# A change to a kernel

A Trainium2 kernel in raw Bass. Each change is traced through the code before it is run; then its result is given, and at the end why.

## The inputs

From the reference program:

~~~python
D_MODEL = 2048
BATCH = 1
SEQ = 512
DEPTH = 1
GLA_HEADS = 4
GLA_KEY_WIDTH = D_MODEL // 2
GLA_VAL_WIDTH = D_MODEL
GLA_DK = GLA_KEY_WIDTH // GLA_HEADS
GLA_DV = GLA_VAL_WIDTH // GLA_HEADS
GLA_GATE_RANK = 16
GLA_GATE_NORMALIZER = 16.0
GLA_CHUNK = 64
CONV_CHANNELS = D_MODEL
CONV_KERNEL = 31
PEER_HEADS = 8
PEER_N_KEYS = 128
PEER_N_EXPERTS = PEER_N_KEYS * PEER_N_KEYS
PEER_DKEY = 256
PEER_HALF = PEER_DKEY // 2
PEER_TOPK = 16
PEER_TOKEN_BLOCK = 128
EPS = 1e-6
IN_SIZES = (GLA_KEY_WIDTH, GLA_KEY_WIDTH, GLA_VAL_WIDTH, GLA_VAL_WIDTH,
            GLA_GATE_RANK, GLA_GATE_RANK, 2 * CONV_CHANNELS, D_MODEL, D_MODEL)
IN_WIDTH = 2 * GLA_KEY_WIDTH + 2 * GLA_VAL_WIDTH + 2 * GLA_GATE_RANK + 2 * CONV_CHANNELS + 2 * D_MODEL
kernel_name = "hybrid_gla_conformer_peer_encoder"
_drawn_inputs = setup_inputs
def setup_inputs(seed: int = 0) -> dict:
    key = jax.random.key(seed)
    ks = jax.random.split(key, 24)
    L, D = DEPTH, D_MODEL
    def nrm(k, shape, scale):
        return jax.random.normal(k, shape, jnp.float32) * scale
    return {
        "x": nrm(ks[0], (BATCH, SEQ, D), 1.0),
        "norm1_g": 1.0 + nrm(ks[1], (L, D), 0.02),
        "w_in": nrm(ks[2], (L, D, IN_WIDTH), D ** -0.5),
        "gla_gk_fwd_w": nrm(ks[3], (L, GLA_GATE_RANK, GLA_KEY_WIDTH), GLA_GATE_RANK ** -0.5),
        "gla_gk_fwd_b": nrm(ks[4], (L, GLA_KEY_WIDTH), 0.1),
        "gla_gk_bwd_w": nrm(ks[5], (L, GLA_GATE_RANK, GLA_KEY_WIDTH), GLA_GATE_RANK ** -0.5),
        "gla_gk_bwd_b": nrm(ks[6], (L, GLA_KEY_WIDTH), 0.1),
        "gla_onorm_g": 1.0 + nrm(ks[7], (L, GLA_HEADS, GLA_DV), 0.02),
        "gla_w_o": nrm(ks[8], (L, GLA_VAL_WIDTH, D), GLA_VAL_WIDTH ** -0.5),
        "conv_w": nrm(ks[9], (L, CONV_KERNEL, CONV_CHANNELS), CONV_KERNEL ** -0.5),
        "conv_b": nrm(ks[10], (L, CONV_CHANNELS), 0.01),
        "conv_ln_g": 1.0 + nrm(ks[11], (L, CONV_CHANNELS), 0.02),
        "conv_ln_b": nrm(ks[12], (L, CONV_CHANNELS), 0.01),
        "conv_w_pw2": nrm(ks[13], (L, CONV_CHANNELS, D), CONV_CHANNELS ** -0.5),
        "w_out": nrm(ks[14], (L, D, D), D ** -0.5),
        "norm2_g": 1.0 + nrm(ks[15], (L, D), 0.02),
        "peer_w_q": nrm(ks[16], (L, D, PEER_HEADS * PEER_DKEY), D ** -0.5),
        "peer_keys": nrm(ks[17], (L, PEER_HEADS, 2, PEER_N_KEYS, PEER_HALF), PEER_HALF ** -0.5),
        "peer_u": nrm(ks[18], (L, PEER_N_EXPERTS, D), D ** -0.5),
        "peer_v": nrm(ks[19], (L, PEER_N_EXPERTS, D), PEER_HEADS ** -0.5),
        "final_norm_g": 1.0 + nrm(ks[20], (D,), 0.02),
    }
def setup_inputs(seed=0):
    import zlib
    import numpy as np
    out = dict(_drawn_inputs(seed))
    spreads = {}
    factors = {'gla_gk_fwd_b': 3.084,
     'gla_gk_bwd_b': 3.06,
     'gla_onorm_g': 46.358,
     'conv_b': 4.042,
     'conv_ln_g': 40.974,
     'conv_ln_b': 80.518,
     'final_norm_g': 23.715,
     'norm2_g': 15.858}
    for name, (base, spread) in spreads.items():
        noise = np.random.default_rng([zlib.crc32(name.encode()), seed]).standard_normal(out[name].shape)
        drawn = base * np.exp(spread * noise) if base else spread * noise
        out[name] = __import__('jax').numpy.asarray(drawn.astype(out[name].dtype))
    for name, factor in factors.items():
        out[name] = (out[name] * factor).astype(out[name].dtype)
    return out
~~~

## The kernel

This version passes the check below. Parts that the changes do not touch are left out, as marked.

~~~python
import concourse.bass as bass
from concourse import mybir
from contextlib import ExitStack
import numpy as np
P = 128
F32 = mybir.dt.float32
U32 = mybir.dt.uint32
I32 = mybir.dt.int32
ALU = mybir.AluOpType
ACT = mybir.ActivationFunctionType
AX = mybir.AxisListType
D = 2048
T = 512
KT = D // P
NB = T // P
HEADS = 4
DK = 256
DV = 512
# ... lines 19 to 23 left out
PH = 8
NK = 128
# ... lines 26 to 38 left out
NB2 = NB - 2
# ... lines 40 to 43 left out
RING = 4
# ... lines 45 to 47 left out
(P1, P2, P5, P6, P3, P7, P4) = range(7)
# ... lines 49 to 51 left out
SUMS = 16
SB_GLU0 = HEADS * HEAD_TILES
# ... lines 54 to 72 left out
SIDE = 3 * PH
SLOTS = 4
WHOLE_UNITS = 2 * PH + 1
WHOLE = WHOLE_UNITS * TOP
STEPS = UNITS * TOP
BLOCK3 = SIDE * TOP
HALF = D // 2
ROW2 = HALF + D
EXPERTS = NK * NK
PITCH = EXPERTS
# ... lines 83 to 93 stand in the diff
IT_AT = (2, 5)
X1_AT = 89
GB_FIRST_AT = (7, 8)
GB_AT = 89
# ... lines 98 to 102 left out
NORM1_AT = 111
QUERY1_AT = 116
FIND_AT = 6
PAIR_UNIT = 2 * PH - 3
# ... lines 107 to 119 stand in the diff
COPY3_AT = TOP // 2
PARTS_AT = (1, 2, 4, 5, 7, 8, 9, 10)
EXP_AT = 11
GATE_OUT_AT = 12
SCORES_AT = 13
SUMS_AT, ROOTS_AT, SCALE_AT = 9, 12, 14
QUERY_FROM, QUERY_STEP = 4, 4
class Chain:
    def __init__(self, eng, sem):
        self.eng, self.sem, self.n = eng, sem, 0
    def enter(self):
        self.start = self.n
    def leave(self):
        self.wait()
        self.eng.sem_inc(self.sem, self.start - self.n)
# ... lines 135 to 138 left out
    def wait(self, but=0):
        self.eng.wait_ge(self.sem, self.n - but)
# ... lines 141 to 143 left out
def hold(eng, sem, value, passed):
    eng.wait_ge(sem, value)
    eng.sem_inc(passed, 1)
def hybrid_block(nc, x, x_t, col_rows, w_in, w_v, w_ga, w_gb, w_gk, gk_f_w, gk_b_w, w_o, w_oq, w_pw2, w_pwq, w_out, norm2_g, w_q,
                 keys, uv_tab, u2_tiles, uv2_tab, dots_tab, final_g, out):
    def piece(w, at):
        return w[bass.ds(at, 1)].rearrange("a p f -> p (a f)")
    ctx = ExitStack()
    with ctx:
# ... lines 153 to 170 left out
        RU, MG = YB, YB + 2 * SLOTS * D
        SG = MG + 4096
# ... lines 173 to 223 left out
        sum_sets = ((q_s1, q_s2, q_s4), (k_s1, k_s2, k_s4))
# ... lines 225 to 255 left out
        qh2 = view(arena_c, SG + 1200, 2, T2)
        junk_h = hT[:, :, 0:P]
        s_2 = view(arena_c, MG, 2, NB2, NK)
# ... lines 259 to 322 left out
        def v_part(n, first, count):
            at = D if n < WHOLE else HALF
            return slot_of(n)[:, at + first * 512:at + (first + count) * 512]
        def landed(n):
            if n < WHOLE:
                return uv_ready[n % SLOTS], 16 * (n // SLOTS + 1)
            s, turn = (n - WHOLE) % SLOTS2, (n - WHOLE) // SLOTS2 + 1
# ... lines 330 to 350 left out
        w_in_slot = [sem(f"w_slot{s}") for s in range(RING)]
        w_used = sem("w_used")
# ... lines 353 to 363 left out
        mm = sem("mm")
# ... lines 365 to 371 left out
        w_sum = sem("w_sum")
# ... lines 373 to 377 left out
        o_mm = sem("o_mm")
# ... lines 379 to 391 left out
        og0 = dict(mm=sem("og0_mm"), sig=sem("og0_sig"), used=sem("og0_used"))
        og1 = dict(mm=sem("og1_mm"), sig=sem("og1_sig"), used=sem("og1_used"))
# ... lines 394 to 402 left out
        out0 = dict(mm=sem("out0_mm"), free=sem("out0_free"))
        out1 = dict(mm=sem("out1_mm"), free=sem("out1_free"))
        out2 = dict(mm=sem("out2_mm"), free=sem("out2_free"))
# ... lines 406 to 418 left out
        s_free = sem("s_free")
# ... lines 420 to 457 left out
        def quarter_of(which, j, t):
            if which == 2:
                return v_tok[:, 2 * t:2 * t + 2, j * (DV // 2):(j + 1) * (DV // 2)]
            return (qT, kT)[which][:, j, token_half(t)]
        def in_bank(which, bank):
            if which == 2:
                return ps[bank][:].rearrange("p (b c) -> p b c", c=DV // 2)
# ... lines 465 to 468 left out
        def product_count(h, which, product):
            return h * PRODUCTS + (7 * which + product + 1)
        def weight_half(slot, first):
            return wring[:, slot * TILE + first * HALF_TILE:slot * TILE + (first + 1) * HALF_TILE]
        def weight_cols(slot, j):
            return w_quart(slot)[:, :, j * (DV // 2):(j + 1) * (DV // 2)]
        def reached(m, first, count):
            at = m * NB * NB + first
            return reach[:, at:at + (count - 1) * (NB + 1) + 1:NB + 1, :]
# ... lines 478 to 483 stand in the diff
            sp.dma_start(wgk, w_gk).then_inc(wgk_in, 16)
            for c in range(4):
                sp.dma_start(hT[:, 4 * c:4 * c + 4, :], x_t[:, 4 * c:4 * c + 4, :]).then_inc(x_in[c], 16)
            def load(n, i, per, src):
                hold(sp, w_used, i * per + (n + 1), sp_passed)
                sp.dma_start(slot_all(n), src).then_inc(w_in_slot[n % RING], 16)
            def loads(n, i, per, w, at, count):
                for m in range(count):
                    load(n + m, i, per, piece(w, at + m))
            with sp.Fori(0, HEADS) as h:
                loads(0, h, HEAD_TILES, w_in, h * 2 + WQ, 2)
                loads(2, h, HEAD_TILES, w_in, h * 2 + WK, 2)
                for n, quart in enumerate((0, 2, 1, 3)):
                    loads(4 + n, h, HEAD_TILES, w_v, h * 4 + quart, 1)
            def pair_loads(first, w_gate, o_gate, w_val, o_val):
                with sp.Fori(0, KT // 2) as i:
                    loads(first, i, 4, w_gate, i * 2 + o_gate, 2)
                    loads(first + 2, i, 4, w_val, i * 2 + o_val, 2)
            def row_loads(first, w, o):
                with sp.Fori(0, KT // 4) as i:
                    loads(first, i, 4, w, i * 4 + o, 4)
            pair_loads(SB_GLU0, w_in, WGATE, w_in, WGLU)
            row_loads(SB_OG0, w_in, WOG)
            def group_loads(first, w_gate, w_val):
                with sp.Fori(0, KT // 4) as i:
                    loads(first, i, 8, w_gate, i * 4, 4)
                    loads(first + 4, i, 8, w_val, i * 4, 4)
# ... lines 511 to 513 left out
            row_loads(SB_WQ0, w_q, 0)
            loads(SB_GLU1, 0, 4, w_in, WGATE, 2)
            loads(SB_GLU1 + 2, 0, 4, w_in, WGLU, 2)
            loads(SB_GB0, 0, 4, w_in, WGB, 4)
            with sp.Fori(0, 2) as i:
                for turn in range(2):
                    first = SB_OG1 + 10 * turn
                    loads(first, i, 20, w_in, i * 8 + (WOG + 4 * turn), 4)
                    loads(first + 4, i, 20, w_in, i * 4 + (WGB + 4 + 2 * turn), 2)
                    loads(first + 6, i, 20, w_in, i * 4 + (WGATE + 2 + 2 * turn), 2)
                    loads(first + 8, i, 20, w_in, i * 4 + (WGLU + 2 + 2 * turn), 2)
            with sp.Fori(0, 3) as j:
                for a in range(2):
                    loads(SB_MA1 + 4 * a, j, 12, w_in, j * 4 + (WGA + 2 * a), 2)
                    loads(SB_MA1 + 4 * a + 2, j, 12, w_o, j * 4 + 2 * a, 2)
                loads(SB_MA1 + 8, j, 12, w_in, j * 2 + (WGATE + 10), 2)
                loads(SB_MA1 + 10, j, 12, w_in, j * 2 + (WGLU + 10), 2)
            for a in range(2):
                loads(SB_MA1_LAST + 4 * a, 0, 8, w_in, WGA + 12 + 2 * a, 2)
                loads(SB_MA1_LAST + 4 * a + 2, 0, 8, w_o, 12 + 2 * a, 2)
            loads(SB_GB1, 0, 4, w_in, WGB + 12, 4)
            row_loads(SB_PW1, w_pw2, 0)
            row_loads(SB_OUT1, w_out, 0)
            row_loads(SB_WQ1, w_q, 0)
            pair_loads(SB_MA2, w_in, WGA, w_o, 0)
# ... lines 539 to 550 stand in the diff
            def last_half(half):
                return slice(half * (D // 2), (half + 1) * (D // 2))
            sp.wait_ge(fin_y, NB)
            sp.dma_start(out_d[NB - 1][:, last_half(0)], y_last[:, last_half(0)]).then_inc(out_done, 16)
            sp.wait_ge(fin_y_act, 2)
            sp.dma_start(out_d[NB - 1][:, last_half(1)], y_last[:, last_half(1)]).then_inc(out_done, 16)
            sp.wait_ge(out_done, 16 * (NB + 1))
        @block.gpsimd
        def _(pool):
            G = nc.gpsimd
            G.memset(ident[:], 0.0).then_inc(const_step, 1)
            pool.wait_ge(const_step, 1)
            G.affine_select(out=ident[:], in_=ident[:], compare_op=ALU.not_equal, fill=1.0, base=0,
                            pattern=[[-1, P]], channel_multiplier=1).then_inc(consts, 1)
            G.memset(ones_d, 1.0 / D).then_inc(consts, 1)
            G.memset(later, 1.0).then_inc(const_step, 1)
            pool.wait_ge(const_step, 2)
            G.affine_select(out=later, in_=later, compare_op=ALU.is_ge, fill=0.0, base=-1,
                            pattern=[[-1, P]], channel_multiplier=1).then_inc(consts, 1)
            G.memset(reset, 1.0).then_inc(const_step, 1)
            pool.wait_ge(const_step, 3)
            G.memset(reset.rearrange("p (c t) -> p c t", t=P)[:, :, 0:1], 0.0).then_inc(consts, 1)
            G.iota(iota_i, pattern=[[1, TOP]], base=0, channel_multiplier=0).then_inc(const_step, 1)
            pool.wait_ge(const_step, 4)
            G.tensor_copy(iota16[:], iota_i).then_inc(consts, 1)
            for b in range(NB2):
                G.iota(row_base_i[:, b:b + 1], pattern=[[1, 1]], base=b * P * PITCH, channel_multiplier=PITCH)\
# ... lines 578 to 615 stand in the diff
                pool.wait_ge(idx_ready, U + 1)
                for k in range(TOP):
                    n = U * TOP + k
                    pool.wait_ge(row_used, n + 1)
# ... lines 620 to 623 left out
            for n in range(2):
                pool.wait_ge(u_out[n], 16 * GROUPS // 2)
            for U in range(WHOLE_UNITS, UNITS):
                pool.wait_ge(idx_ready, U + 1)
                for k in range(TOP):
# ... lines 629 to 632 left out
                    if lies_over(n) >= WHOLE:
                        pool.wait_ge(sum_used, lies_over(n) - WHOLE + 1)
# ... lines 635 to 637 left out
        def _(act):
# ... lines 639 to 646 left out
            with act.Fori(0, HEADS) as h:
                act.dma_start(gkw[0:RANK, :], gk_f_w[0][:, bass.ds(h * DK, DK)]).then_inc(gkw_in, 16)
                act.dma_start(gkw[32:32 + RANK, :], gk_b_w[0][:, bass.ds(h * DK, DK)]).then_inc(gkw_in, 16)
                def copy_out(which, product, j, t):
                    act.wait_ge(mm, product_count(h, which, product))
                    A(quarter_of(which, j, t), in_bank(which, bank_of(which, product)), ACT.Copy, scale=SCALES[which])\
                        .then_inc(copied, 1)
                for which in range(2):
                    copy_out(which, P1, 0, 0)
                    copy_out(which, P5, 1, 1)
                for u in range(4):
# ... lines 658 to 666 left out
                    A(t_e, t_d, ACT.Exp, scale=1.0 / 16 if fwd else -1.0 / 16).then_inc(z_dec, 1)
                    A(dec[:, u, 0:3], dif[:, 0:3], ACT.Exp, scale=1.0 / 16).then_inc(z_dec, 1)
                    act.wait_ge(z_dec, h * 12 + (3 * u + 2))
                    A(t_d, t_d, ACT.Exp, scale=-1.0 / 16 if fwd else 1.0 / 16).then_inc(z_dec, 1)
# ... lines 671 to 677 stand in the diff
                for e in range(NB):
                    act.wait_ge(o_mm, h * 4 + (e + 1))
                    A(sq_o[:, e, :], ps[e][:], ACT.Square).then_inc(o_sum, 1)
# ... lines 681 to 684 left out
            def gates0(name, dst, w, base=0):
                p = pair[name]
                with act.Fori(0, KT // 4) as i:
# ... lines 688 to 694 left out
            def og0_silu(n):
                act.wait_ge(og0["mm"], n + 1)
# ... lines 697 to 737 left out
            def queries_out(hg, m, nb, qh):
                for c in range(2):
                    act.wait_ge(pq_mm, hg * 2 + (c + 1))
                    A(qh[:, c, 0:nb * P], ps[4 * m + c][:, 0:nb * P], ACT.Copy).then_inc(pq_ev, 1)
            def scores_out(hg, m, nb, scores, scale=1.0):
                for c in range(2):
                    act.wait_ge(s_mm, hg * 2 + (c + 1))
                    A(scores(c), ps[4 * m + 2 + c][:, 0:nb * NK].rearrange("p (b n) -> p b n", n=NK),
                      ACT.Copy, scale=scale).then_inc(s_ev, 1)
# ... lines 747 to 786 left out
            def og1_silu(j, s):
                for m in range(2):
                    act.wait_ge(og1["mm"], 4 * j + 2 * s + m + 1)
# ... lines 790 to 805 left out
            def beside(s):
# ... lines 807 to 854 left out
                if 0 <= s - QUERY1_AT < 2 * PH and (s - QUERY1_AT) % 2 == 0:
                    h = (s - QUERY1_AT) // 2
                    queries_out(PH + h, h % 2, 1, qh1)
                    scores_out(PH + h, h % 2, 1, lambda c: s_1[:, c, h:h + 1, :])
# ... lines 859 to 863 left out
                elif PH - 1 <= U < SIDE - 1 and U != PAIR_UNIT + 1 and k == EXP_AT:
                    exponentials(U + 1, 1, work_1 if U + 1 < 2 * PH else work_2)
                if s + 1 in M2_STEPS:
                    gates2(M2_STEPS.index(s + 1))
                if s == X2_AT:
# ... lines 869 to 871 left out
                if s == NORM2_AT:
# ... lines 873 to 877 left out
                if s == NORM2_AT + 1:
                    norm2_root(2)
                    norm2_root(3)
                if NORM2_AT + 3 <= s < NORM2_AT + 5:
                    norm2_out(s - NORM2_AT - 1)
# ... lines 883 to 893 stand in the diff
                    if s == first + SUMS_AT:
                        if first == BLOCK3:
                            gains_load()
# ... lines 897 to 910 left out
            def dots_out(g):
# ... lines 912 to 915 left out
                for b in range(NB2):
# ... lines 917 to 920 left out
            for s in range(2, STEPS):
                if s >= len(EARLY):
                    expert(s // TOP, s % TOP)
                if s >= WHOLE:
                    k = s % TOP
                    act.wait_ge(w_ready, s + 1)
                    if s - SLOTS >= WHOLE:
                        act.wait_ge(sum_used, s - SLOTS - WHOLE + 1)
# ... lines 929 to 947 left out
        def _(dve):
# ... lines 949 to 966 left out
            def add_squares(t, other, n=1):
                return V.tensor_tensor(sq_x[:, t:t + n, :], sq_x[:, t:t + n, :], sq_x[:, other:other + n, :], ALU.add)
# ... lines 969 to 976 left out
            V.tensor_scalar(rstd_x, ps[0][:], EPS, None, ALU.add).then_inc(n1_ms, 1)
# ... lines 978 to 986 left out
            V.tensor_tensor(h_1, lower[:, :, token_half(1)], lower[:, :, token_half(0)], ALU.subtract).then_inc(n1_done, 1)
            dve.wait_ge(n1_done, KT + 1)
            V.tensor_tensor(h_2, upper[:, :, token_half(1)], h_1, ALU.subtract).then_inc(n1_done, 1)
            V.tensor_tensor(h_3, upper[:, :, token_half(1)], lower[:, :, token_half(1)], ALU.subtract).then_inc(n1_done, 1)
            dve.wait_ge(n1_done, KT + 3)
            V.tensor_tensor(h_4, upper[:, :, token_half(0)], h_2, ALU.subtract).then_inc(n1_done, 1)
            for d in range(2):
# ... lines 994 to 1000 stand in the diff
                    V.scalar_tensor_tensor(quarter_of(which, *to), in_bank(which, bank_of(which, product)), SCALES[which],
                                           quarter_of(which, *other), ALU.mult, ALU.add).then_inc(summed, 1)
                    dve.wait_ge(summed, h * ADDS + (7 * which + n))
                def add_quarter(which, n, other, to, source):
# ... lines 1005 to 1022 stand in the diff
                    dve.wait_ge(z_exp, h * 8 + (2 * u + 1))
                    chain.step(V.tensor_scalar(t_l, ps[u][:], bias, 0.0, ALU.add, ALU.min))
                    dve.wait_ge(z_ln, h * 4 + (u + 1))
                    chain.step(V.tensor_tensor(t_l, t_l, t_abs, ALU.subtract))
                    chain.step(V.tensor_tensor_scan(t_b, reset, t_l, 0.0, ALU.mult, ALU.add))
                    b3 = t_b.rearrange("p (c t) -> p c t", t=P)
                    src = b3
                    if d:
                        chain.step(V.tensor_tensor(t_l, t_b, t_l, ALU.subtract))
                        src = t_l.rearrange("p (c t) -> p c t", t=P)
                    ref = src[:, :, REF]
                    chain.mark(V.tensor_tensor(t_d.rearrange("p (c t) -> p c t", t=P), src,
                                               src[:, :, REF:REF + 1].broadcast_to([P, NB, P]), ALU.subtract))
                    chain.step(V.tensor_tensor(dif, b3[:, :, P - 1], ref, ALU.subtract))
                    chain.step(V.tensor_tensor(dif[:, 0:3], dif[:, 0:3], src[:, 1:4, REF], ALU.add))
# ... lines 1038 to 1047 left out
                    for lag in (1, 2, 3):
# ... lines 1049 to 1055 left out
                            near = q_all[:, 0:n, :] if lag == 1 else reached(m, NB * (lag - 1), n)
                            step = dec[:, u, lag - 1:3]
                        ins = V.tensor_tensor(far, near, step.unsqueeze(2).broadcast_to([P, n, P]), ALU.mult)
                        if lag < 3:
# ... lines 1060 to 1070 stand in the diff
                    if e < NB - 1:
                        chain.step(ins)
                    else:
                        ins.then_inc(o_added, 1)
                dve.wait_ge(o_stat, h + 1)
                V.tensor_scalar(rstd_o, ps[6][:], float(D) / DV, EPS, ALU.mult, ALU.add).then_inc(o_ms, 1)
# ... lines 1077 to 1088 left out
            with dve.Fori(0, KT // 4) as i:
                chain.enter()
                for m in range(2):
# ... lines 1092 to 1098 left out
                    for r in range(TAPS):
                        for t in range(2):
# ... lines 1101 to 1103 left out
                            if r == 0:
                                ins = V.tensor_scalar(dst, upad0[:, t, 0:P], tap, cols[:, bass.ds(tile, 1), R_CB],
                                                      ALU.mult, ALU.add)
# ... lines 1107 to 1120 left out
            def add_tiles(first):
# ... lines 1122 to 1124 left out
                V.tensor_tensor(sq0[:, 0, :], sq0[:, 0, :], sq0[:, 1, :], ALU.add).then_inc(ln0["added"], 1)
            def merge0(n):
# ... lines 1127 to 1132 left out
                if n >= 4:
                    V.tensor_tensor(mg0[:, n - 4, :], tmp0, mg0[:, n - 4, :], ALU.add).then_inc(mg0_done, 1)
# ... lines 1135 to 1147 left out
            V.tensor_scalar(rstd0, ps[1][:, 0:P], EPS, None, ALU.add).then_inc(ln0["ms"], 1)
# ... lines 1149 to 1158 left out
            for g in range(4):
                dve.wait_ge(out0["mm"], g + 1)
                dst = x2[:, 4 * g:4 * g + 4, 0:P]
                V.tensor_tensor(dst, by_tile(ps[g % 2][:]), dst, ALU.add).then_inc(out0["free"], 1)
# ... lines 1163 to 1193 left out
            def topk_parts(first, count, nb, scores, w, place_in):
                vals, best, ee, es, idxf = w["vals"], w["best"], w["ee"], w["es"], w["idxf"]
                def halves(b):
# ... lines 1197 to 1200 left out
                    if b == nb - 1:
                        V.tensor_copy(idxf, w["idx_u"]).then_inc(s_free, count)
                        dve.wait_ge(s_free, first + count)
# ... lines 1204 to 1210 left out
                def places():
                    V.tensor_tensor(ee, best, best[:, :, 0:1].broadcast_to([P, nb, TOP]),
                                    ALU.subtract).then_inc(sm_in, count)
# ... lines 1214 to 1265 left out
            def add_row(n):
# ... lines 1267 to 1273 left out
                V.scalar_tensor_tensor(dst, by_tile(row), act_w[:, k:k + 1], dst, ALU.mult, ALU.add).then_inc(row_used, 1)
# ... lines 1275 to 1313 left out
            def mb1_merge(n):
# ... lines 1315 to 1324 left out
                V.tensor_tensor(dst, tmp1, dst, ALU.add).then_inc(mg1_done, 1)
            def merge2(n):
# ... lines 1327 to 1333 left out
                else:
                    chain.step(V.tensor_tensor(sigm2, val, sigm2, ALU.mult))
                    V.tensor_tensor(dst, sigm2, dst, ALU.add).then_inc(p["use"], 1)
            def beside(s):
# ... lines 1338 to 1346 left out
                if 0 <= s - XC_AT < 2:
# ... lines 1348 to 1350 left out
                    for g in range(4 * (s - XC_AT), 4 * (s - XC_AT) + 4):
                        dst = cv[:, 2 * g:2 * g + 2, P:T]
                        V.tensor_tensor(dst, dst, mean, ALU.subtract).then_inc(ln1["xc"], 1)
                if s == RSTD_AT:
                    dve.wait_ge(ln1["sq_used"], KT)
                    V.tensor_scalar(rstd1, ps[1][:, 0:T1], EPS, None, ALU.add).then_inc(ln1["ms"], 1)
# ... lines 1357 to 1370 left out
                if s in RES1_AT:
# ... lines 1372 to 1374 left out
                    dve.wait_ge(out1["mm"], g + 1)
                    dst = x2[:, 4 * g:4 * g + 4, P:2 * P]
                    V.tensor_tensor(dst, by_tile(ps[4 + g % 2][:]), dst, ALU.add).then_inc(out1["free"], 1)
# ... lines 1378 to 1384 left out
                if s in RES2_AT:
# ... lines 1386 to 1389 left out
                    for b in range(2):
                        dve.wait_ge(out2["mm"], 2 * g + b + 1)
                        dst = x2[:, 4 * g:4 * g + 4, (2 + b) * P:(3 + b) * P]
                        V.tensor_tensor(dst, by_tile(ps[2 * (g % 2) + b][:]), dst, ALU.add).then_inc(out2["free"], 1)
# ... lines 1394 to 1429 left out
            def close_block2():
                dve.wait_ge(sum_used, BLOCK3 - WHOLE)
# ... lines 1432 to 1447 left out
            for U in range(UNITS):
                topk = []
                head = U - (PH - 1)
# ... lines 1451 to 1486 left out
            for q in (2, 3):
                V.scalar_tensor_tensor(by_tile(sum_last[:, (q - 2) * 512:(q - 1) * 512]), by_tile(v_part(end, q, 1)),
                                       act_w[:, TOP - 1:TOP], x2[:, 4 * q:4 * q + 4, (NB - 1) * P:NB * P],
                                       ALU.mult, ALU.add).then_inc(fin_last, 1)
# ... lines 1491 to 1510 left out
        def _(pe):
# ... lines 1512 to 1519 left out
            def tile_ready(n, i=None, per=0):
                if i is None:
                    pe.wait_ge(w_in_slot[n % RING], 16 * (n // RING + 1))
                else:
                    pe.wait_ge(w_in_slot[n % RING], i * (16 // RING * per) + 16 * (n // RING + 1))
            pe.sem_inc(w_used, RING)
# ... lines 1526 to 1542 left out
            def project(slot, act_in, bank, lo=0, hi=T, at=0, normed=None):
                for k in range(KT):
# ... lines 1545 to 1548 left out
                    if k == 0:
                        last.then_inc(w_used, 1)
# ... lines 1551 to 1575 left out
            for h in range(HEADS):
                def half_product(weights, act_in, bank, n, normed=False):
# ... lines 1578 to 1584 left out
                    last.then_inc(mm, 1)
                    return first
                def v_product(weights, act_in, bank, n):
                    for b in range(2):
                        for k in range(KT // 2):
                            if b == 0 and k % QUART == 0 and n < 2:
                                tile_ready(4 + n + 2 * (k // QUART), h, HEAD_TILES)
                            elif b == 0 and k % QUART == 0 and n != P4:
                                pe.wait_ge(w_sum, h * SUMS + (8 + k + (n - 1)))
# ... lines 1594 to 1597 left out
                    last.then_inc(mm, 1)
# ... lines 1599 to 1603 left out
                def columns_wait(which, n):
                    if n in (P1, P4):
                        tile_ready(2 * which + n // P4, h, HEAD_TILES)
                    elif n != P2:
                        pe.wait_ge(w_sum, h * SUMS + (4 * which + n - 1))
                    if h == 0 and n >= 2 and n != P3:
                        pe.wait_ge(n1_done, KT + (1, 2, 0, 3, 4)[n - 2])
                    if n == P3:
# ... lines 1612 to 1614 left out
                    if n == P4:
# ... lines 1616 to 1626 left out
                def v_wait(n):
                    if n < 4:
                        added_by(1, (U2, C12, U3, C21)[n])
                    if n == P3:
# ... lines 1631 to 1633 left out
                    if n == P4:
                        copied_by(2, E5)
                first = seven(0, q_wait, (weight_half(0, 0), weight_half(0, 1), weight_half(1, 0), weight_half(1, 1)),
                              sum_sets[0], lambda *to: half_product(*to, normed=h == 0))
                if h:
                    first[P1].then_inc(w_used, 1)
                first[P4].then_inc(w_used, 1)
                first = seven(1, k_wait, (weight_half(2, 0), weight_half(2, 1), weight_half(3, 0), weight_half(3, 1)),
                              sum_sets[1], half_product)
                first[P4].then_inc(w_used, 2)
                pe.wait_ge(gkw_in, h * 32 + 32)
                pe.wait_ge(glow_done, 2)
                if h:
                    pe.wait_ge(ot_ev, h * 4)
                for u in range(4):
                    rank = slice(32 * (u // 2), 32 * (u // 2) + RANK)
                    M(ps[u][:], gkw[rank, (u % 2) * P:(u % 2) * P + P], glow[rank, :],
                      start=True, stop=True).then_inc(z_mm, 1)
                first = seven(2, v_wait, [[weight_cols(n, j), weight_cols(n + 2, j)] for n, j in
                                          ((0, 0), (1, 0), (0, 1), (1, 1))],
                              [[sum_sets[n][i].rearrange("p (k c) -> p k c", c=DV // 2) for n in range(2)]
                               for i in range(3)], v_product)
                first[P1].then_inc(w_used, 1)
                first[P4].then_inc(w_used, 3)
# ... lines 1658 to 1661 left out
                for e in range(NB):
# ... lines 1663 to 1667 left out
                    last.then_inc(o_mm, 1)
            heads_sum(HEADS - 1)
# ... lines 1670 to 1674 left out
            def pairs(name, first, val_in, lo, hi, base=0):
                p = pair[name]
                with pe.Fori(0, KT // 4) as i:
# ... lines 1678 to 1682 left out
            for n in range(8):
                if n == 4:
                    pe.wait_ge(pair["glu0"]["use"], 2 + 8)
                two_tiles(SB_OG0 + 2 * n, None, 0, hT, n, 0, P).then_inc(og0["mm"], 1)
# ... lines 1687 to 1689 left out
            def columns(first, i, per, tokens, bank):
                for s in range(4):
                    tile_ready(first + s, i, per)
                    for k in range(QUART):
# ... lines 1694 to 1696 left out
                        if k == 0:
                            last.then_inc(w_used, 1)
# ... lines 1699 to 1720 left out
            def project_out(i, first, lhs, nb, bank0, out, ready=None):
                for g in range(2):
                    for s in range(4):
# ... lines 1724 to 1726 left out
                        for k in range(QUART):
                            kk = s * QUART + k
                            for b in range(nb):
# ... lines 1730 to 1733 left out
                                if k == 0 and b == 0:
                                    last.then_inc(w_used, 1)
                                if kk == KT - 1:
                                    last.then_inc(out["mm"], 1)
# ... lines 1738 to 1756 left out
            def out0_group(g):
                for s in range(4):
# ... lines 1759 to 1761 left out
                    for k in range(QUART):
# ... lines 1763 to 1767 left out
                        if k == 0:
                            last.then_inc(w_used, 1)
                last.then_inc(out0["mm"], 1)
# ... lines 1771 to 1775 left out
            def first_query(c, lo, hi):
                for k in range(lo, hi):
# ... lines 1778 to 1780 left out
                    if k == (KT - 4 if c else 0):
                        last.then_inc(w_used, 1)
# ... lines 1783 to 1819 left out
            with pe.Fori(0, 2) as i:
                for turn in range(2):
                    first = SB_OG1 + 10 * turn
                    for n in range(4):
                        if n == 2:
                            pe.wait_ge(pair["mb1"]["sig"], i * 2 + (turn + 2))
                        pe.wait_ge(og1["used"], i * 8 + (4 * turn + n + 1))
                        tile_ready(first + n, i, 20)
                        project(first + n, hT, 4 + n, P, T).then_inc(og1["mm"], 1)
                    pe.wait_ge(og1["used"], i * 8 + (4 * turn + 4 + 1))
                    two_tiles(first + 4, i, 20, hT, 4, P, 2 * P).then_inc(pair["mb1"]["gate"], 1)
                    glu1(first + 6, i, 20, 1 + turn, i, 2)
                    pe.wait_ge(pair["mb1"]["sig"], i * 2 + (turn + 3))
# ... lines 1833 to 1874 left out
            with pe.Fori(0, 2) as i:
                project_out(i, SB_OUT2, lambda kk, b: mgT2[:, kk, b * P:b * P + P], NB2, 0, out2)
# ... lines 1877 to 1883 left out
            def dot_group(first, i, per, m, count):
                pe.wait_ge(u_ev, count)
                for t in range(2):
                    tile_ready(first + t, i, per)
                    for k in range(QUART):
                        kk = t * QUART + k
                        for b in range(NB2):
                            last = M(ps[4 + 2 * m + b][:], h2T2[:, kk, b * P:b * P + P], w_quart(first + t)[:, k, :],
                                     start=kk == 0, stop=kk == KT // 2 - 1)
                            if k == 0 and b == 0:
                                last.then_inc(w_used, 1)
                last.then_inc(u_mm, 1)
            def dot_groups(first, done, count):
                with pe.Fori(0, count // 2) as i:
                    for m in range(2):
                        dot_group(first + 2 * m, i, 4, m, i * 4 + (2 * done + 2 * m + 2))
            whole_query(2 * PH, SB_WQ2)
            head_scores(2 * PH, 0, NB2, qh2)
            whole_query(2 * PH + 1, SB_WQ2 + 2)
# ... lines 1903 to 1911 stand in the diff
                    M(ps[bank + q][:], ident[:], x2[:, 4 * q:4 * q + 4, b * P:b * P + P], start=True, stop=False)
            def sums(n):
                for q in range(2):
# ... lines 1915 to 1920 left out
            pe.wait_ge(u_ev, 4 + 2 * GROUPS)
            pe.wait_ge(row_used, SLOTS + WHOLE)
            residual(2, 4)
            for s in range(WHOLE, STEPS):
# ... lines 1925 to 1928 left out
                pe.wait_ge(diag1_ready, s - WHOLE + 1)
                sums(s)
                if U >= SIDE - 2:
                    continue
                tile = SB_WQ19 + 2 * (U - WHOLE_UNITS)
                first = (k - QUERY_FROM) * QUERY_STEP
                if 0 <= first < 2 * KT:
                    for step in range(first, first + QUERY_STEP):
# ... lines 1937 to 1941 left out
                        if kk == 0:
                            last.then_inc(w_used, 1)
                        if kk == KT - 1:
                            last.then_inc(pq_mm, 1)
                if k == SCORES_AT - 1:
# ... lines 1947 to 2003 left out
~~~

## The check

Each version is built for the chip and then run in the instruction-level simulator with its race detector on. The run must end, and the outputs must be finite and agree with the reference within bounds. A version can fail by a data race, a semaphore race, a deadlock, NaN or inf, wrong values, a read of memory that it has not written, or a refusal by the build. The simulator fills memory that was never written with NaN and refuses most reads of bytes that still belong to an earlier tile.

## Change 1, to the kernel above

~~~diff
--- before.py
+++ after.py
@@ -83,11 +83,9 @@
 SLOTS2 = 5
 AHEAD = 6
 GROUPS = EXPERTS // 512
-EARLY_GROUPS = 24
 SB_U2 = SB_WQ2 + 4
-SB_WQ18 = SB_U2 + 2 * EARLY_GROUPS
-SB_U2_REST = SB_WQ18 + 2
-SB_WQ19 = SB_U2_REST + 2 * (GROUPS - EARLY_GROUPS)
+SB_WQ18 = SB_U2 + 2 * GROUPS
+SB_WQ19 = SB_WQ18 + 2
 TURN_AT = (6, 20, 32, 43, 55, 64, 73, 82, 90)
 OG_AT = (4, 7)
 OG_AT_FIRST = (6, 9)
@@ -107,13 +105,14 @@
 FIRST_OF_PAIR, SECOND_OF_PAIR = (0, 3, 6), (7, 12, 13)
 EARLY = {0: 3, 1: 4, 2: 5, 3: 6}
 BEHIND_HEAD = {1: 2, 2: 4, 3: 5}
-M2_STEPS = tuple(P + 4 + 7 * n // 2 for n in range(16))
-X2_AT = P + 34
-RES2_AT = (P + 62, P + 65, P + 69, P + 72)
-NORM2_AT = P + 73
-QUERY2_AT = P + 82
-QUERY17_AT = P + 84
-DOTS_STEPS = tuple(P + 86 + 7 * g // 4 for g in range(GROUPS))
+M2_STEPS = tuple(P + 4 + 15 * n // 4 for n in range(16))
+X2_AT = P + 36
+RES2_AT = (P + 66, P + 69, P + 73, P + 76)
+NORM2_AT = P + 77
+QUERY2_AT = P + 86
+QUERY17_AT = P + 88
+QUERY18_AT = WHOLE
+DOTS_STEPS = tuple(P + 91 + 5 * g // 3 for g in range(GROUPS))
 assert DOTS_STEPS[-1] < WHOLE - 1
 COPY_AT = 11
 CLOSE_AT = BLOCK3 + 1
@@ -478,6 +477,28 @@
         def reach_flat(m, first, count):
             at = m * NB * NB + first
             return reach[:, at:at + count, :].rearrange("p b t -> p (b t)")
+        def weight_sums(eng, do, n, set_of, a11, a12, a21, a22):
+            s1, s2, s4 = set_of
+            do(s1, a21, a22, ALU.add).then_inc(w_sum, 1)
+            eng.wait_ge(w_sum, n + 1)
+            do(s2, s1, a11, ALU.subtract).then_inc(w_sum, 1)
+            eng.wait_ge(w_sum, n + 2)
+            do(s4, a12, s2, ALU.subtract).then_inc(w_sum, 1)
+            do(a21, a11, a21, ALU.subtract).then_inc(w_sum, 1)
+        def column_sums(eng, do, h, which):
+            slot = 2 * which
+            eng.wait_ge(w_in_slot[slot], 16 * (2 * h + 1))
+            eng.wait_ge(w_in_slot[slot + 1], 16 * (2 * h + 1))
+            weight_sums(eng, do, h * SUMS + 4 * which, sum_sets[which], weight_half(slot, 0), weight_half(slot, 1),
+                        weight_half(slot + 1, 0), weight_half(slot + 1, 1))
+        def value_sums(eng, do, h, chunk):
+            slot = 2 * chunk
+            eng.wait_ge(w_in_slot[slot], 16 * (2 * h + 2))
+            eng.wait_ge(w_in_slot[slot + 1], 16 * (2 * h + 2))
+            eng.wait_ge(mm, product_count(h, chunk, P3))
+            weight_sums(eng, do, h * SUMS + 8 + 4 * chunk,
+                        [a.rearrange("p (k c) -> p k c", c=DV // 2) for a in sum_sets[chunk]],
+                        weight_cols(slot, 0), weight_cols(slot + 1, 0), weight_cols(slot, 1), weight_cols(slot + 1, 1))
         @block.sync
         def _(sp):
             sp.dma_start(cols[:], col_rows).then_inc(cols_in, 16)
@@ -539,12 +560,9 @@
             pair_loads(SB_MB2, w_in, WGB, w_pw2, 0)
             row_loads(SB_OUT2, w_out, 0)
             loads(SB_WQ2, 0, 0, w_q, 0, 4)
-            with sp.Fori(0, EARLY_GROUPS // 2) as i:
+            with sp.Fori(0, GROUPS // 2) as i:
                 loads(SB_U2, i, 4, u2_tiles, i * 4, 4)
-            loads(SB_WQ18, 0, 0, w_q, 4, 2)
-            with sp.Fori(0, (GROUPS - EARLY_GROUPS) // 2) as i:
-                loads(SB_U2_REST, i, 4, u2_tiles, i * 4 + 2 * EARLY_GROUPS, 4)
-            loads(SB_WQ19, 0, 0, w_q, 6, 10)
+            loads(SB_WQ18, 0, 0, w_q, 4, 12)
             for b in range(NB - 1):
                 sp.wait_ge(fin_y, b + 1)
                 sp.dma_start(out_d[b], y_ready[b]).then_inc(out_done, 16)
@@ -578,38 +596,7 @@
                     .then_inc(const_step, 1)
             pool.wait_ge(const_step, 6)
             G.tensor_copy(row_base, row_base_i).then_inc(consts, 1)
-            def weight_sums(n, set_of, a11, a12, a21, a22):
-                s1, s2, s4 = set_of
-                G.tensor_tensor(s1, a21, a22, ALU.add).then_inc(w_sum, 1)
-                pool.wait_ge(w_sum, n + 1)
-                G.tensor_tensor(s2, s1, a11, ALU.subtract).then_inc(w_sum, 1)
-                pool.wait_ge(w_sum, n + 2)
-                G.tensor_tensor(s4, a12, s2, ALU.subtract).then_inc(w_sum, 1)
-                G.tensor_tensor(a21, a11, a21, ALU.subtract).then_inc(w_sum, 1)
-            def by_cols(a):
-                return a.rearrange("p (k c) -> p k c", c=DV // 2)
-            for h in range(HEADS):
-                turn = 2 * h + 1
-                for which in range(2):
-                    slot = 2 * which
-                    pool.wait_ge(w_in_slot[slot], 16 * turn)
-                    pool.wait_ge(w_in_slot[slot + 1], 16 * turn)
-                    if h:
-                        if which == 0:
-                            pool.wait_ge(mm, product_count(h - 1, 2, P3))
-                        else:
-                            pool.wait_ge(o_mm, h * 4)
-                    weight_sums(h * SUMS + 4 * which, sum_sets[which],
-                                weight_half(slot, 0), weight_half(slot, 1),
-                                weight_half(slot + 1, 0), weight_half(slot + 1, 1))
-                for chunk in range(2):
-                    slot = 2 * chunk
-                    pool.wait_ge(w_in_slot[slot], 16 * (turn + 1))
-                    pool.wait_ge(w_in_slot[slot + 1], 16 * (turn + 1))
-                    pool.wait_ge(mm, product_count(h, chunk, P3))
-                    weight_sums(h * SUMS + 8 + 4 * chunk, [by_cols(a) for a in sum_sets[chunk]],
-                                weight_cols(slot, 0), weight_cols(slot + 1, 0),
-                                weight_cols(slot, 1), weight_cols(slot + 1, 1))
+            column_sums(pool, G.tensor_tensor, 0, 0)
             def column(idx, m, k):
                 return bass.IndirectOffsetOnAxis(ap=idx[:, m, k:k + 1], axis=0)
             for U in range(WHOLE_UNITS):
@@ -671,7 +658,7 @@
                     act.wait_ge(z_qk, h * 4 + (u + 1))
                     if u == 2:
                         copy_out(2, P1, 0, 0)
-                copy_out(2, P5, 1, 1)
+                        copy_out(2, P5, 1, 1)
                 for j in range(NB):
                     act.wait_ge(sc_mm, h * 4 + (j + 1))
                     A(pair_w[:, j, :], ps[j][:], ACT.Copy).then_inc(sc_ev, 1)
@@ -883,11 +870,15 @@
                 if s == QUERY2_AT:
                     queries_out(2 * PH, 0, NB2, qh2)
                     scores_out(2 * PH, 0, NB2, lambda c: s_2[:, c])
-                if s == QUERY17_AT or (2 * PH <= U < SIDE - 2 and k == SCORES_AT - 1):
-                    queries_out(2 * PH + 1 if s == QUERY17_AT else U + 2, 0, NB2, qh2)
-                if 2 * PH - 1 <= U < SIDE - 2 and k == SCORES_AT:
-                    act.wait_ge(s_free, U + 2)
-                    scores_out(U + 2, 0, NB2, lambda c: s_2[:, c])
+                for head, at in ((2 * PH + 1, QUERY17_AT), (2 * PH + 2, QUERY18_AT)):
+                    if s == at:
+                        queries_out(head, 0, NB2, qh2)
+                if WHOLE_UNITS <= U < SIDE - 2 and k == SCORES_AT - 1:
+                    queries_out(U + 2, 0, NB2, qh2)
+                if s == QUERY18_AT or (2 * PH - 1 <= U < SIDE - 2 and U != 2 * PH and k == SCORES_AT):
+                    head = 2 * PH + 2 if s == QUERY18_AT else U + 2
+                    act.wait_ge(s_free, head)
+                    scores_out(head, 0, NB2, lambda c: s_2[:, c])
                 if s in DOTS_STEPS:
                     dots_out(DOTS_STEPS.index(s))
                 for blocks, first in (([0, 1], BLOCK3), ([2], BLOCK3 + 2 * TOP)):
@@ -994,7 +985,7 @@
                 rank = slice(32 * d, 32 * d + RANK)
                 V.tensor_tensor(glow[rank, :], ps[1][rank, :], rstd_x[rank, :], ALU.mult).then_inc(glow_done, 1)
             dve.wait_ge(consts, 6)
-            with dve.Fori(0, HEADS) as h:
+            for h in range(HEADS):
                 chain.enter()
                 def add_product(which, n, product, other, to):
                     dve.wait_ge(mm, product_count(h, which, product))
@@ -1005,18 +996,28 @@
                     V.tensor_tensor(quarter_of(which, *to), quarter_of(which, *source), quarter_of(which, *other), ALU.add)\
                         .then_inc(summed, 1)
                     dve.wait_ge(summed, h * ADDS + (7 * which + n))
-                def add_out(which):
+                def add_first(which):
                     dve.wait_ge(copied, h * COPIES + (2 * which + E1))
                     add_product(which, U2, P6, (0, 0), (1, 0))
                     add_product(which, C11, P2, (0, 0), (0, 0))
+                def add_rest(which):
                     dve.wait_ge(copied, h * COPIES + (2 * which + E5))
                     add_quarter(which, C12_PART, (1, 0), (0, 1), (1, 1))
                     add_product(which, C12, P3, (0, 1), (0, 1))
                     add_product(which, U3, P7, (1, 0), (1, 0))
                     add_quarter(which, C22, (1, 0), (1, 1), (1, 1))
                     add_product(which, C21, P4, (1, 0), (1, 0))
-                add_out(0)
-                add_out(1)
+                add_first(0)
+                if h:
+                    dve.wait_ge(o_mm, h * 4)
+                else:
+                    dve.wait_ge(w_sum, 4)
+                column_sums(dve, V.tensor_tensor, h, 1)
+                add_rest(0)
+                value_sums(dve, V.tensor_tensor, h, 0)
+                add_first(1)
+                add_rest(1)
+                value_sums(dve, V.tensor_tensor, h, 1)
                 for u in range(4):
                     d, m = u // 2, u % 2
                     bias = cols[:, bass.ds(h * MT + (8 * d + m), 1), R_GK]
@@ -1060,11 +1061,16 @@
                             chain.step(ins)
                         else:
                             ins.then_inc(z_reach, 1)
-                add_out(2)
+                    if u == 2:
+                        add_first(2)
+                add_rest(2)
                 for j in range(NB):
                     hold(dve, sc_ev, h * 4 + (j + 1), dve_passed)
                     V.copy_predicated(pair_w[:, j, j * P:j * P + P], later.bitcast(U32), ps[4 + j][:, 0:P])\
                         .then_inc(sc_done, 1)
+                if h < HEADS - 1:
+                    dve.wait_ge(mm, product_count(h, 2, P3))
+                    column_sums(dve, V.tensor_tensor, h + 1, 0)
                 for e in range(1, NB):
                     dve.wait_ge(o_sum, h * 4 + (e + 1))
                     ins = V.tensor_tensor(sq_o[:, 0, :], sq_o[:, 0, :], sq_o[:, e, :], ALU.add)
@@ -1903,9 +1909,8 @@
             for m in range(2):
                 dot_group(SB_U2 + 2 * m, None, 0, m, 2 + 2 * m)
             head_scores(2 * PH + 1, 0, NB2, qh2)
-            dot_groups(SB_U2 + 4, 2, EARLY_GROUPS - 2)
+            dot_groups(SB_U2 + 4, 2, GROUPS - 2)
             whole_query(2 * PH + 2, SB_WQ18)
-            dot_groups(SB_U2_REST, EARLY_GROUPS, GROUPS - EARLY_GROUPS)
             head_scores(2 * PH + 2, 0, NB2, qh2)
             def residual(b, bank):
                 for q in range(2):
~~~

### Trace

1. Hunks in order.
- Constants: `EARLY_GROUPS` and `SB_U2_REST` go; `SB_WQ18` follows all dot tiles.
- Step constants shift; `QUERY18_AT = WHOLE` (17·16 = 272, taking `TOP` as 16); `DOTS_STEPS` runs 219 to 270.
- New `weight_sums`, `column_sums`, `value_sums` take an engine; they touch `w_sum`, `w_in_slot`, `mm`, `sum_sets`, `wring`.
- SP: one loop of dot loads, then 12 `w_q` tiles.
- Pool: keeps only `column_sums(..., 0, 0)`.
- ACT: `copy_out(2, P5, 1, 1)` moves to the end of u == 2.
- ACT `beside`: head 18's queries and scores move to s = 272.
- DVE: head loop unrolled; `add_out` split; sums inserted; `add_first(2)` at the end of u == 2; next head's q sums.
- PE: dot groups joined; `whole_query(18)` follows them.

2. `w_sum` counts, `SUMS = 16`. Pool gives 1 to 4. DVE passes `wait_ge(w_sum, 4)`, then gives k sums 5 to 8, v chunk 0 9 to 12, chunk 1 13 to 16, q of head 1 17 to 20; head 3 ends at 64. The order matches n = 16h + 0, 4, 8, 12. Can increments from two engines mix? DVE adds none before 4, and Pool adds none after. On the old Pool the same numbering held. Inside `weight_sums`, s1 and s2 are waited before they are read. `do(a21, a11, a21)` follows the wait for s2, so s1's read of a21 is over. SBUF inputs at partition 0 are legal on DVE.

3. Waits removed with the Pool block. Slot waits `16 * turn` return as 16(2h+1) and 16(2h+2). `mm >= product_count(h-1, 2, P3)` returns before `column_sums(h + 1, 0)`; `o_mm >= h*4` returns before the k sums; `mm >= product_count(h, chunk, P3)` sits in `value_sums`. None is lost. PE reads of a21 come only at P7, after `w_sum` 4·which + 4; P1 reads a11, P2 reads a12 side data, P4 a22.

4. Cycle in the q and k products? Product order P1, P2, P5, P6, P3, P7, P4 is 0 to 6; `mm` for head 0: q 1 to 7, k 8 to 14, v 15 to 21. `add_first(0)` needs mm 4 and 2, which need `w_sum` 1 and 2 from Pool. The k sums need slots 2, 3 at 16: those loads wait `w_used >= 3, 4`, met by the initial `sem_inc(w_used, RING)`. `add_rest(0)` needs mm 5 to 7. `value_sums(h, 0)` needs slots 0, 1 at 32: loads 4 and 5 wait `w_used >= 5, 6`. For h = 0 the printed PE lines give only one increment in `seven(0)`, at P4, making 5; the next printed ones come at k's P4. If 6 came only there, DVE would block before `add_first(1)`, and k's P3/P4 waits probably need it. The count resolves this: per head `w_used` must rise by 8. Printed for h > 0: 1 + 1 + 2 + 1 + 3 = 8. For h = 0 the `if h` drops one, so 7 are printed; the missing one lies earlier, evidently the `project` of `wgk` (`k == 0` increments `w_used`), whose call is left out. So for h = 0 the count is 5 before q and 6 at q P4.

5. Head 1: base 8; after head 0 `w_used` = 12. Loads 8 to 11 need 9 to 12. Load 9 (slot 1) needs 10: after head 0 k P4 the count is 8, v P1 gives 9, v P4 gives 12. Load 12 needs 13 (q P1), load 13 needs 14 (q P4). So v tiles 4 and 5 land after q P4, which depends on DVE only through `add_rest(0)` and earlier. `value_sums(h, 0)` is not blocked by k. `value_sums(h, 1)` needs loads 6, 7, released at k P4, after `add_rest(1)` began. No cycle. Load 4 overwrites slot 0 at q P1 for h > 0 while q still reads slot 0? That release is one tile behind the ring by construction: load 12 is n = 4, slot 0, wait `i*8 + 5 = 13`. The increments ride on `first[...]`, whose choice is in left-out lines; the diff does not touch PE there.

6. Reader of slot 0 on the sums side: q sums for head h + 1 finish on DVE before PE's P6 and P7 waits; against load 12, the ordering runs through PE's waits exactly as listed in `columns_wait`, and the placement of `first[P1]` is not printed. For h > 0 DVE's q sums end at `w_sum` 16h + 4. The verdict cannot rest on this.

7. `column_sums(h + 1, 0)` sits after the `copy_predicated` loop and before the `o_sum` adds. It needs slots 0, 1 at 16(2h+3): loads released by v P1 and v P4, which precede `sc_mm`. `o_mm` needs `sc_done`, already issued. PE's next q P5 needs `w_sum`, now given. `o_added` comes later than the sums but nothing in the sums needs it. The wait `o_mm >= h*4` is met before head h starts on PE.

8. ACT at u == 2: `copy_out(2, P5)` needs mm 17 (head 0). v P5 waits `added_by(1, U3)` and `w_sum` 9 and 13, all issued by DVE before the u loop. ACT reaches it after `z_qk >= 3`, which DVE gives inside u = 2. DVE's `add_first(2)` needs `copied` E1 and mm 18, 16; v P6 waits `C21` of k and `w_sum` 10, 14. Neither needs u = 3 work. `copied` order stays q1, q5, k1, k5, v1, v5. Does v share a bank with the z matmul in `ps[3]`, still unread at u = 2? `bank_of` is left out; for their banks the n < 4 products wait only on k adds, so these banks were likely already free of z.

9. New timing of sums against z buffers: chunk 1 sums now finish before the u loop; any aliasing of `sum_sets` with `t_l` or `reach` is in left-out lines. The `o_mm` wait that guards set 1 is kept.

10. Unrolled head loop: `chain.leave` subtracts `n - start` after its own wait, so each trip returns the semaphore to `start`. Does `self.n` return too? Lines 135 to 138 are left out. If `leave` does not reset `n`, trip 2 waits for a value the semaphore never reaches; the later `Fori` loop calls `chain.enter()` on the same object after a `leave`, which requires that reset, or DVE would hang. A repeated decrement follows a wait on the same engine, as in a run-time loop.

11. Tail. SP order: dot tiles 64, then `w_q` 4 to 15; `SB_WQ19 = SB_WQ18 + 2` maps to tile 6, matching. `SB_WQ18` stays a multiple of 4 from `SB_U2`. `dot_groups(SB_U2 + 4, 2, 30)`: last wait 14·4 + 4 + 2 + 2 = 64, as before. Last dots step 219 + 51 = 270 < 271. Head 18: `pq_mm` comes after group 31's matmuls, which need `u_ev` 64 from `dots_out(29)` at s = 267. At s = 272 ACT copies queries, waits `s_free >= 18` (heads up to 17 searched; scores 17 written at U = 15, k = 13), then scores. U = 16 no longer issues head 18; U = 17 to 21 issue 19 to 23. Each head appears once. PE's `sums(272)` follows `head_scores(18)`; the position of `beside(s)` relative to `diag1_ready` is left out, but `head_scores` needs only `pq_ev`, and `scores_out` waits only on it. DVE's search of head 18 in unit 17 starts at part 1, after ACT's step 272.

12. No printed line shows a certain fault. The riskiest new accesses are DVE's writes to `sum_sets[1]`, closed by `dve.wait_ge(o_mm, h * 4)` and `mm >= product_count(h, chunk, P3)`, and head 18's `s_2` write, closed by `act.wait_ge(s_free, head)`. A hang at s = 272 or a race through unprinted aliases remains possible. The forecast is a pass.

Verdict before the run: it passes the check (chance of passing: 66 in 100).

### Result

The version deadlocked.

~~~text
DeadlockException: Deadlock detected!
simulate(): machine quiescent with 37 timeline(s) still parked — deadlock:
  Core 0: SP waits for PE, PE waits for DVE, DVE waits for SP.
  The program has branches, so an instruction said to be still to come may never run.
  Core 0: SP is stuck at I-123 (EventSemaphore, just before kernel.py:510): w_used (Sem115) is 5 and must be >= 6. PE I-16338 (Matmult, kernel.py:1587) would add 2, but comes 10 instructions after I-16327, where PE is stuck; 245 more instructions would add to it.
  Core 0: PE is stuck at I-16327 (
~~~

## Trying a fix

SP holds for `w_used >= 6` and reads 5: the initial `RING` of 4 plus the 1 at q's `first[P4]`. That hold is `load(5)` of head 0, for slot 1, whose second half q's P4 still reads. The next increment is the 2 at k's `first[P4]`, PE I-16338. DVE, however, stands in the new `value_sums(..., h, 0)`, which waits for slots 0 and 1 at 32 ahead of `add_first(1)`. PE, at I-16327, needs DVE before it reaches k's P4, likely for a bank that k's adds empty; the message is cut there. Step 4 saw this cycle and dismissed it with an earlier increment that the value 5 rules out. The repair has to put the wait for tile 5 after k's adds, since `C21` already consumes k's P4; a place between `add_first(1)` and `add_rest(1)` would rest on unprinted bank waits.

~~~diff
--- before.py
+++ after.py
@@ -1015,7 +1015,7 @@
                 column_sums(dve, V.tensor_tensor, h, 1)
                 add_rest(0)
-                value_sums(dve, V.tensor_tensor, h, 0)
                 add_first(1)
                 add_rest(1)
+                value_sums(dve, V.tensor_tensor, h, 0)
                 value_sums(dve, V.tensor_tensor, h, 1)
                 for u in range(4):
~~~

After `add_rest(1)` k's P4 has run, `w_used` is 7, and tiles 4 to 6 can load. Tile 7 needs 8, given by v's P1, which needs only k's `U2` and tiles 4 and 6. Head 1's q and k sums are likewise released by products that DVE has not yet blocked. The `w_sum` numbering stays 5 to 8, 9 to 12, 13 to 16. Unprinted buffer aliases, v's banks at u == 2 and the new tail remain untested behind the first deadlock. Chance of passing: 73 in 100.

The patched version passed the check.

The run confirms that the moved `value_sums` call cures the deadlock; it was not run on a chip. Chunk 0's sums no longer precede k's adds. The cause's "has to" is too strong: the printed lines also allow a release of slot 1 at k's `first[P1]`, untested alone. Nor does q's P4 "still" read slot 1 when the run stops: PE has gone on to k's products, and only the increment is late. The forecast's "needs only" is false: v's P1 also follows `gkw_in`, `glow_done` and the z matmuls. The bank wait was a guess at left-out lines.

## Why change 1 failed

The rule comes from the code and the message: a wait that stands before the work its own release needs is never met. The increment by 2 also stands in the earlier passing kernel. There Pool held the slot wait, so DVE's `add_out(1)` ran freely and PE reached P4. A chip would hang too: the Trainium skill, "Debugging Trainium Hangs", names unsatisfiable semaphore waits as a cause.

The trace in hindsight. Step 4 stated the cycle: "If 6 came only there, DVE would block before `add_first(1)`". It then dismissed it with "the missing one lies earlier, evidently the `project` of `wgk`", an increment in no printed line. `wgk` is loaded by its own DMA on `wgk_in`, outside the ring, so it frees no slot. The printed seven increments are consistent: `if h: first[P1]` releases the previous head's last tile, so head 0 has none.

Step 5 inherited the error. After head 0 `w_used` is 11, not 12. Load 12 needs 13, given at q P4; load 13 needs 14, given at k P4. Loads 6 and 7 need 7 (k P4) and 8 (v P1). So "`value_sums(h, 0)` is not blocked by k" and "No cycle" are false, and tile 5 lands after k P4, not q P4. The step's own puzzle, slot 0 overwritten "at q P1" while q still reads it, exposed the miscount. In step 7, loads 8 and 9 need 9 and 10, both given at v P4; that step's order holds in the patched version. The line that makes PE wait for DVE before k's P4 is left out, so the printed code shows the late release but not the whole cycle; the message closes it. Step 12 leaves this wait out of its risks.

To carry over. When a wait moves onto another engine, count the semaphore that releases it from the increments in the code and find which instruction reaches the value. Then check that nothing that instruction needs, directly or through other engines, stands behind the moved wait.
